# A change to a kernel

A Trainium2 kernel in raw Bass. Each change is traced through the code before it is run; then its result is given, and at the end why.

## The inputs

From the reference program:

~~~python
D_MODEL = 1024
BATCH = 1
SEQ = 512
DEPTH = 2
GRID_W = 64
CTX_LEN = 256
N_EVEN = (DEPTH + 1) // 2
N_ODD = DEPTH // 2
HEAD_DIM = 64
ATTN_HEADS = (D_MODEL // 2) // HEAD_DIM
ATTN_KV_HEADS = ATTN_HEADS // 4
ATTN_GROUP = ATTN_HEADS // ATTN_KV_HEADS
WINDOW = 128
ATTN_BLOCK = 128
ROPE_BASE = 10000.0
HGRN_EXPAND = 128
HGRN_WIDTH = D_MODEL // 2
HGRN_HEADS = HGRN_WIDTH // HGRN_EXPAND
HGRN_DK = HGRN_EXPAND
HGRN_DV = HGRN_EXPAND
CHUNK = 64
RET_HEADS = 4
RET_DK = D_MODEL // RET_HEADS
RET_DV = 2 * RET_DK
RET_BASE = 10000.0
FFN_HIDDEN = -(-8 * D_MODEL // (3 * 256)) * 256
A_Q = ATTN_HEADS * HEAD_DIM
A_KV = ATTN_KV_HEADS * HEAD_DIM
EVEN_PARTS = (('a_q', A_Q), ('a_k', A_KV), ('a_v', A_KV), ('b_q', HGRN_WIDTH), ('b_ff', HGRN_WIDTH),
              ('b_fb', HGRN_WIDTH), ('b_i', HGRN_WIDTH), ('b_g', HGRN_WIDTH))
EVEN_IN = A_Q + 2 * A_KV + 5 * HGRN_WIDTH
EVEN_OUT = A_Q + HGRN_HEADS * HGRN_DV
ODD_OUT = RET_HEADS * RET_DV
EPS = 1e-6
DEPTH_2 = 1
def setup_inputs(seed=0):
    out = dict(first_inputs(seed))
    for name, value in second_inputs(seed + 1).items():
        if name != "x":
            out[name + "_2"] = value
    return out
def setup_inputs(seed=0):
    import zlib
    import numpy as np
    out = dict(_drawn_inputs(seed))
    spreads = {}
    factors = {'norm_g': 4.55,
     'attn_qk_norm_g': 8.0,
     'attn_sink': 8.0,
     'hgrn_out_norm_g': 8.0,
     'hgrn_lb': 8.0,
     'norm_w_2': 7.304,
     'ada_b_2': 8.0,
     'a_log_2': 2.966,
     'dn_norm_w_2': 8.0,
     'final_norm_w_2': 2.786}
    for name, (base, spread) in spreads.items():
        noise = np.random.default_rng([zlib.crc32(name.encode()), seed]).standard_normal(out[name].shape)
        drawn = base * np.exp(spread * noise) if base else spread * noise
        out[name] = jnp.asarray(drawn.astype(out[name].dtype))
    for name, factor in factors.items():
        out[name] = (out[name] * factor).astype(out[name].dtype)
    return out
~~~

## The kernel

This version passes the check below. Parts that the changes do not touch are left out, as marked.

~~~python
from collections import namedtuple
from contextlib import ExitStack
import numpy as np
import concourse.bass as bass
from concourse import mybir
F32 = mybir.dt.float32
F32R = mybir.dt.float32r
U32 = mybir.dt.uint32
ALU = mybir.AluOpType
ACT = mybir.ActivationFunctionType
AX_X = mybir.AxisListType.X
P = 128
D = 1024
DC = D // P
LAT, CTX = 512, 256
TOK = LAT + CTX
# ... lines 17 to 21 left out
GLA_H = 4
DN_H = 8
NEG = -1e30
def constants():
    f = np.float32
# ... lines 27 to 33 stand in the diff
        for i in range(32):
            rot[b + i, b + 32 + i] = -1.0
# ... lines 36 to 39 left out
    inv = f(10000.0) ** (-np.arange(16, dtype=f) / f(16))
    ang = np.concatenate([(tok // 64).astype(f)[:, None] * inv, (tok % 64).astype(f)[:, None] * inv], axis=-1)
    out["axial"] = np.stack([np.tile(np.cos(ang).T, (4, 1)), np.tile(np.sin(ang).T, (4, 1))], 1).astype(f)
    theta = f(1.0) / (f(10000.0) ** np.linspace(0.0, 1.0, P, dtype=f))
# ... lines 44 to 83 left out
    half = np.arange(P) // 64
    chunk = np.arange(5)
    rows = 2 * chunk[None, :, None] + half[:, None, None] == np.arange(10)[None, None, :]
# ... lines 87 to 151 left out
        self.part = part
# ... lines 153 to 159 left out
def wait(eng, sem, count):
    if not isinstance(count, int) or count > 0:
        eng.wait_ge(sem, count)
# ... lines 163 to 179 left out
def program(nc, io):
# ... lines 181 to 187 left out
    with ExitStack() as top:
        def sem(name):
            return top.enter_context(nc.semaphore(name))
        places = {}
        def sb(scope, name, shape, dtype=F32):
            size = -(-int(np.prod(shape[1:])) * 4 // 32) * 32
            at = room.take(size)
            scope.callback(room.give, at, size)
            places[name] = at
            return nc.alloc_sbuf_tensor_at(name, shape, dtype, offset=at)
        def psum(scope, name, shape):
            return scope.enter_context(nc.psum_tensor(name, shape, F32))
        def stage_block():
# ... lines 201 to 207 stand in the diff
        scale_of = sb(top, "scale_of", [P, 2, 2, 2, DC])
        scale_2 = sb(top, "scale_2", [P, DC])
        def cols(name):
            a, b = SMALL[name]
            return small[:, a:b]
        eps_col = cols("eps")
        small_loaded, loaded = sem("vectors_loaded"), sem("inputs_loaded")
# ... lines 215 to 220 left out
        def issue(sp, parity_of, t_expr, src, index, words):
            wait(sp, lo_ready, t_expr - 1)
# ... lines 223 to 262 left out
        def linear(name, x_hi, x_lo, units, evac_act=None, evac_dve=None, source=None, ahead=False,
# ... lines 264 to 270 left out
            with ExitStack() as own:
# ... lines 272 to 341 left out
                def of_pe(pe):
# ... lines 343 to 362 left out
                    def body(t, j, last):
                        if side is not None and "pe" in side:
                            side["pe"](pe, t)
                        hi = w_hi[:, slot_of(j), 0:words].rearrange("p (k n) -> p k n", k=kc)
                        lo = w_lo[:, slot_of(j), 0:words].rearrange("p (k n) -> p k n", k=kc)
# ... lines 368 to 431 left out
        def chain(jobs, acc, ahead=False):
# ... lines 433 to 502 left out
            def of_pe(pe):
                for w in tiles:
                    kc, nt = w.kc, w.words // w.kc
                    hi = w_hi[:, w.index % 2, 0:w.words].rearrange("p (k n) -> p k n", k=kc)
                    lo = w_lo[:, w.index % 2, 0:w.words].rearrange("p (k n) -> p k n", k=kc)
# ... lines 508 to 541 left out
        def share_weight_buffers(scope):
# ... lines 543 to 545 left out
            ring.buffers = [sb(scope, f"shared{shared_scopes[0]}_w_{part}", [P, 2, SLOT], F32R) for part in ("hi", "lo")]
            scope.callback(drop)
        shared_scopes = [0]
        ALL = [(0, LAT), (LAT, CTX)]
        ONLY_LAT = [(0, LAT)]
        def feature_units(segs, nt=256):
# ... lines 552 to 558 stand in the diff
            S = norm_sem
            done = {k: norm_done.get(k, 0) for k in S}
            sums = 1 if beside else DC
            def source(scope):
                if home is not None:
                    squares, rstd, total = home
                    if total is None:
                        total = psum(scope, f"norm{n}_total", [P, 2, 512])
                else:
                    squares = sb(scope, f"norm{n}_squares", [P, 2, T])
                    rstd = sb(scope, f"norm{n}_rstd", [P, T])
                    total = psum(scope, f"norm{n}_total", [P, 2, 512])
                scaled = squares
                def of_act(act, behind_squares=None):
                    for landed_sem, count in inputs:
                        act.wait_ge(landed_sem, count)
                    for c in range(0 if beside else DC):
                        if c >= 2:
                            act.wait_ge(S["summed"], done["summed"] + c - 1)
# ... lines 578 to 587 left out
                def root(act):
                    act.wait_ge(S["summed"], done["summed"] + sums)
                    for b, (s, m, _, _) in enumerate(groups):
                        last = nc.scalar.activation(rstd[:, s:s + m], total[:, b, 0:m], ACT.Sqrt, bias=eps_col,
                                                    scale=1.0 / D)
                    last.then_inc(S["root"], 1)
                def take_hi(act, c):
                    if shifts is not None:
                        shifts["act"](act, c)
                    act.wait_ge(S["scaled"], done["scaled"] + c + 1)
                    if shifts is not None:
                        act.wait_ge(shifts["ready"], c // 4 + 1)
                    for s, m, _, b in groups:
# ... lines 601 to 609 stand in the diff
                            nc.tensor.matmul(total[:, b, 0:m], ones[:], rstd[:, s:s + m], start=True, stop=False)
                        pe.wait_ge(S["squares"], done["squares"] + DC)
                        for b, (s, m, _, _) in enumerate(groups):
                            mm = nc.tensor.matmul(total[:, b, 0:m], ones[:], squares[:, (DC - 1) % 2, s:s + m],
                                                  start=False, stop=True)
                        mm.then_inc(S["summed"], 1)
                    for c in range(0 if beside else DC):
                        pe.wait_ge(S["squares"], done["squares"] + c + 1)
                        for b, (s, m, _, _) in enumerate(groups):
# ... lines 619 to 624 stand in the diff
                    if scales is not None:
                        for c in range(scales_ahead):
                            scales(dve, c)
                        for landed_sem, count in inputs:
                            dve.wait_ge(landed_sem, count)
                    dve.wait_ge(S["root"], done["root"] + 1)
                    nc.vector.reciprocal(rstd[:], rstd[:]).then_inc(S["rstd"], 1)
                    dve.wait_ge(S["rstd"], done["rstd"] + 1)
                    def low(c):
                        dve.wait_ge(S["hi"], done["hi"] + c + 1)
# ... lines 635 to 638 left out
                        last.then_inc(S["lo"], 1)
                    for c in range(DC):
                        if c >= 2:
                            dve.wait_ge(S["lo"], done["lo"] + c - 1)
# ... lines 643 to 648 left out
                        last.then_inc(S["scaled"], 1)
# ... lines 650 to 685 left out
        cut_sem = {"hi": sem("cut_hi"), "lo": sem("cut_lo")}
# ... lines 687 to 693 left out
                        nc.scalar.copy(hi[:, bass.ds(c, 1), :], src[:, bass.ds(c, 1), :]).then_inc(cut_sem["hi"], 1)
                def of_dve(dve):
                    with dve.Fori(0, chunks) as c:
                        dve.wait_ge(cut_sem["hi"], c + (base + 1))
                        nc.vector.tensor_tensor(lo[:, bass.ds(c, 1), :], src[:, bass.ds(c, 1), :],
                                                hi[:, bass.ds(c, 1), :].bitcast(F32), ALU.subtract)\
                            .then_inc(cut_sem["lo"], 1)
                return dict(act=of_act, pe=None, dve=of_dve, ready=cut_sem["lo"], first=base)
# ... lines 702 to 727 left out
                            .then_inc(ffn_sem["hi"], 1)
# ... lines 729 to 731 left out
                        wait(dve, ffn_sem["lo"], t + base)
# ... lines 733 to 736 left out
                        dve.wait_ge(ffn_sem["hi"], t + (base + 1))
# ... lines 738 to 740 left out
                            .then_inc(ffn_sem["lo"], 1)
# ... lines 742 to 746 left out
                    return dict(act=None, pe=None, dve=None, ready=ffn_sem["lo"], first=base)
# ... lines 748 to 752 left out
                                sp.wait_ge(ffn_sem["lo"], base + HALF)
# ... lines 754 to 796 left out
        def add_residual(segs, gates, per_tile, loaded=None, sums=None):
# ... lines 798 to 812 left out
        x_ctx = [None]
# ... lines 814 to 834 left out
        def modulation(tiles, conds, buffer, product, again=False):
# ... lines 836 to 857 left out
            def sum_up(dve, n):
# ... lines 859 to 862 left out
                for i, v in enumerate(whos):
                    wait(dve, mod_summed, sums_before(n) + i)
                    if layer < 2:
                        bias = mod_bias[:, 48 * layer + m:48 * layer + m + 1]
                        out = mods[:, layer, m, v:v + 1]
                    else:
                        bias, out = cols("ada_b")[:, m:m + 1], ada[:, m:m + 1]
# ... lines 870 to 872 left out
            def spread(first, count, over, then=None):
                def part(t):
                    return range(first + count * t // over, first + count * (t + 1) // over)
                def of_sp(sp, t):
                    if first == 0 and t == 0:
                        load_conds(sp)
                    for n in part(t):
                        load(sp, n)
                def of_act(act, t):
                    if first == 0 and t == 0:
                        silu_conds(act)
                def of_dve(dve, t):
                    for n in part(t):
                        sum_up(dve, n)
                    dve.wait_ge(mod_summed, sums_before(part(t).stop))
                    if then is not None and t == over - 1:
                        then(dve)
                return dict(sp=of_sp, act=of_act, dve=of_dve)
            def beside(needed, free, then=None, conds_at=None):
# ... lines 892 to 963 left out
        def group(layer, which, v, first, tokens):
            return (first, tokens, lambda c: scale_of[:, layer, which, v, c:c + 1],
                    lambda c: mods[:, layer, 24 * which + c, v:v + 1])
# ... lines 967 to 995 left out
        x_lat = sb(first_scope, "x_lat_in", [P, DC, LAT])
        x_ctx[0] = sb(first_scope, "x_ctx_in", [P, DC, CTX])
# ... lines 998 to 1007 left out
        sh = {k: sem("shift_" + k) for k in ("conds", "silu", "landed_0", "landed_1", "summed", "copied", "turned", "ready")}
        def shift_pe(pe):
            pe.wait_ge(sh["silu"], 1)
            for half in range(2):
                pe.wait_ge(sh[f"landed_{half}"], 32)
                wait(pe, sh["copied"], half)
# ... lines 1014 to 1016 left out
                mm.then_inc(sh["summed"], 1)
                pe.wait_ge(sh["copied"], half + 1)
                wait(pe, sh["ready"], half)
# ... lines 1020 to 1022 left out
        def shift_act(act, c):
            if c < 2:
                half = c
                act.wait_ge(sh["summed"], half + 1)
                nc.scalar.copy(shift_row[:, half, :], p_shift[0:2, :]).then_inc(sh["copied"], 1)
        def shift_dve(dve, c):
            if c % 4 == 0:
                half = c // 4
                dve.wait_ge(sh["turned"], half + 1)
                bias = mod_bias[:, c:c + 4].rearrange("p (c o) -> p c o", o=1).broadcast_to([P, 4, 2])
                nc.vector.tensor_tensor(mods[:, 0, c:c + 4, :], p_shift_t[:, c:c + 4, :], bias, ALU.add).then_inc(sh["ready"], 1)
        def shift_load(sp, half):
            for part in range(2):
                sp.dma_start(w_shift[half][part][:], io["w_shift"][half][:, 4 * part:4 * part + 4, :])\
# ... lines 1037 to 1040 left out
        with stage_block() as block:
            @block.sync
            def _(sp):
                first_mod["load_conds"](sp)
# ... lines 1045 to 1051 stand in the diff
                    first_mod["load"](sp, n)
                shift_load(sp, 0)
# ... lines 1054 to 1063 left out
        hn = {k: sem("headnorm_" + k) for k in ("tables", "squares", "summed", "root", "rstd", "spread", "normed", "rotated",
# ... lines 1065 to 1079 left out
        def evac_akv(act, t, j, count, res):
            act.wait_ge(unit_done, count(0))
            nc.scalar.copy(qk[:, 4, 0:LAT], res[0][:, 0, :])
            nc.scalar.copy(qk[:, 4, LAT:TOK], res[0][:, 1, 0:CTX]).then_inc(unit_free, 1)
# ... lines 1084 to 1117 left out
        mixed_0 = sb(mix, "mixed_0", [P, DC, TOK])
# ... lines 1119 to 1122 left out
        bound = sb(gla, "hgrn_bound", [P, 6, GLA_H])
        gla_sem = {k: sem("gla_" + k) for k in ("raw", "sigmoid", "silu")}
# ... lines 1125 to 1131 stand in the diff
            def of_dve(dve, t, u, done, out):
                dve.wait_ge(unit_done, done)
# ... lines 1134 to 1172 left out
        with ExitStack() as scope:
            def beside(name, shape, place):
# ... lines 1175 to 1179 left out
            rows = sb(scope, "head_rows", [10, TOK])
# ... lines 1181 to 1191 left out
            with stage_block() as block:
# ... lines 1193 to 1236 left out
                def _(pe):
# ... lines 1238 to 1246 left out
                    def spread(c):
                        pe.wait_ge(hn["rstd"], 2)
                        if c >= 2:
                            pe.wait_ge(hn["normed"], c - 1)
                        for s, m in SEGS:
                            mm = nc.tensor.matmul(p_spread[:, c % 2, s:s + m], part_of_head[:, c, :], rows[:, s:s + m],
                                                  start=True, stop=True)
                        mm.then_inc(hn["spread"], 1)
# ... lines 1255 to 1270 left out
                def _(dve):
                    more = Woven(beside_heads["dve"](dve))
                    a, b = cols("lb")[:, 0:GLA_H], cols("lb")[:, GLA_H:2 * GLA_H]
                    nc.vector.tensor_tensor(bound[:, 0, :], a, b, ALU.max).then_inc(gs["top"], 1)
                    dve.wait_ge(gs["top"], 1)
                    nc.vector.tensor_tensor(bound[:, 1, :], a, bound[:, 0, :], ALU.subtract)
                    nc.vector.tensor_tensor(bound[:, 2, :], b, bound[:, 0, :], ALU.subtract).then_inc(gs["top"], 1)
                    dve.wait_ge(hn["tables"], 80)
                    def normed(c):
# ... lines 1280 to 1316 left out
        with ExitStack() as scope:
# ... lines 1318 to 1320 left out
            total = sb(scope, "attend_total", [P, 4])
            inverse = sb(scope, "attend_inverse", [P, 4])
            p_scores = [psum(scope, f"attend_scores_{g}", [P, 512]) for g in range(2)]
            p_ctx = psum(scope, "attend_ctx_scores", [P, 512])
            p_turned = psum(scope, "attend_turned", [P, 1024])
# ... lines 1326 to 1335 left out
            with stage_block() as block:
# ... lines 1337 to 1393 left out
                def _(dve):
# ... lines 1395 to 1415 left out
                    def normalize(n):
                        dve.wait_ge(aw["exp"], n + 1)
                        nc.vector.reciprocal(inverse[:, n % 4:n % 4 + 1], total[:, n % 4:n % 4 + 1])\
                            .then_inc(aw["reciprocal"], 1)
                        dve.wait_ge(aw["reciprocal"], n + 1)
                        keys = row[:, n % 4, 0:keys_of(n // 8)]
                        nc.vector.tensor_scalar(keys, keys, inverse[:, n % 4:n % 4 + 1], None, ALU.mult)\
                            .then_inc(aw["scaled"], 1)
# ... lines 1424 to 1484 left out
        JOBS = 2 * GLA_H
# ... lines 1486 to 1490 left out
        EO_EARLY = DC - 1
        with ExitStack() as scope:
# ... lines 1493 to 1498 left out
            decay = sb(scope, "hgrn_decay", [P, 2, CH])
# ... lines 1500 to 1505 stand in the diff
            acc1, p_kv = eo_banks[:, early_bank], eo_banks[:, 1 - early_bank]
            p_turned = psum(scope, "hgrn_p_turned", [P, 512])
            p_scores = psum(scope, "hgrn_p_scores", [P, 512])
            p_out = psum(scope, "hgrn_p_out", [P, 2, 512])
# ... lines 1510 to 1514 left out
            def cut_hi(act, c):
                if c == 0:
                    act.wait_ge(unit_done, chained)
                if c >= 4:
                    act.wait_ge(gs["normed"], c - 3)
                nc.scalar.copy(m_hi[:, c, :], mixed_0[:, c, :]).then_inc(cut_sem["hi"], 1)
            def cut_lo(pool, c):
                pool.wait_ge(cut_sem["hi"], c + 1)
                nc.gpsimd.tensor_tensor(m_lo[:, c, :], mixed_0[:, c, :], m_hi[:, c, :].bitcast(F32), ALU.subtract)\
                    .then_inc(cut_sem["lo"], 1)
            def sum_early(pe, u, chunks, of_hi, of_lo):
                w_hi, w_lo = (buf[:, eo_tile % 2, :].rearrange("p (k n) -> p k n", k=DC) for buf in ring.buffers)
                if of_hi:
                    pe.wait_ge(cut_sem["hi"], chunks[-1] + 1)
                    if 0 in chunks:
                        pe.wait_ge(unit_free, chained)
                        if u == 1:
                            pe.wait_ge(gs["states"], JOBS)
                        pe.wait_ge(hi_ready, eo_split + 1)
                        pe.wait_ge(lo_ready, eo_tile + 1)
                if of_lo:
                    pe.wait_ge(cut_sem["lo"], chunks[-1] + 1)
                for k in chunks:
                    for w, x in [(w_hi, m_hi), (w_lo, m_hi)] * of_hi + [(w_hi, m_lo)] * of_lo:
                        for b, (first, m) in enumerate(ALL):
                            nc.tensor.matmul(eo_banks[:, (chained + u) % 2, b, 0:m], w[:, k, u * P:(u + 1) * P],
                                             x[:, k, first:first + m], start=k == 0 and w is w_hi and x is m_hi, stop=False)
# ... lines 1542 to 1564 left out
            def halves(ap):
                return [ap[:, 0:384], ap[:, 384:768]]
            with stage_block() as block:
# ... lines 1568 to 1573 left out
                def _(dve):
                    more = Woven(line0["dve"](dve))
                    def exponents(n):
# ... lines 1577 to 1582 left out
                        if n < JOBS - 1:
                            wait(dve, gs["out"], (n - 1) // 2)
# ... lines 1585 to 1590 left out
                        wait(dve, gs["scores"], n - 1)
# ... lines 1592 to 1601 left out
                    def mask_scores(n):
                        d = n % 2
                        wait(dve, gs["out"], n // 2)
# ... lines 1605 to 1611 left out
                        last.then_inc(gs["masked"], 1)
                    def chain_states(n, first, last):
                        d = n % 2
                        dve.wait_ge(gs["kv"], 2 * n + (1 if first == 0 else 2))
                        for j in range(first, last):
# ... lines 1617 to 1623 left out
                                    .then_inc(gs["link"], 1)
# ... lines 1625 to 1644 stand in the diff
                    exponents(0)
                    for x in range(2):
                        nc.vector.memset(scores[x][:], 0.0)
                    nc.vector.memset(p_scores[:], 0.0).then_inc(gs["zeroed"], 1)
                    dve.wait_ge(gs["zeroed"], 1)
                    more.upto(begin_of[0] - 20)
                    scale_queries(0)
                    for n in range(JOBS):
# ... lines 1653 to 1670 stand in the diff
                    def logarithm(n):
                        act.wait_ge(gs["f"], n + 1)
                        wait(act, gs["turned"], 2 * (n - 1))
                        nc.scalar.activation(k_end[:, n % 2, :], gate_of(n), ACT.Ln).then_inc(gs["ln"], 1)
                        nc.scalar.activation(gate_of(n), gate_of(n), ACT.Identity, scale=-1.0, bias=1.0)\
                            .then_inc(gs["k"], 1)
                    def exponentials(n):
# ... lines 1678 to 1681 left out
                        wait(act, gs["states"], n - 1)
# ... lines 1683 to 1690 left out
                    def copy_turned(n, half):
                        act.wait_ge(gs["turned"], 2 * n + half + 1)
                        wait(act, gs["kv"], 2 * n)
                        nc.scalar.copy(k_end_tok[:, 3 * half:3 * half + 3, :],
                                       p_turned[:, 0:384].rearrange("p (b n) -> p b n", n=P)).then_inc(gs["turned_read"], 1)
                    def square_out(h):
                        act.wait_ge(gs["out"], h + 1)
                        wait(act, gs["normed"], h)
# ... lines 1699 to 1707 stand in the diff
                    more.upto(begin_of[0] - 20)
                    copy_turned(0, 0)
                    copy_turned(0, 1)
                    for n in range(JOBS):
                        more.upto(begin_of[n])
                        if n + 1 < JOBS:
                            logarithm(n + 1)
                            more.upto(step_place(n, "states"))
                            if n == JOBS - 2:
# ... lines 1717 to 1722 left out
                        if n + 1 < JOBS:
                            more.upto(step_place(n, "turn_a"))
                            copy_turned(n + 1, 0)
                            more.upto(step_place(n, "turn_b"))
# ... lines 1727 to 1734 stand in the diff
                        more.upto(step_place(n, "score"))
# ... lines 1736 to 1743 stand in the diff
                    for n in range(JOBS):
                        if n:
# ... lines 1746 to 1748 left out
                        for scaled in (k_end, k_ref):
                            nc.gpsimd.tensor_tensor(scaled[:, n % 2, :], scaled[:, n % 2, :], gate_of(n), ALU.mult)\
# ... lines 1751 to 1755 left out
                def _(pe):
                    more = Woven(line0["pe"](pe))
                    def turn_keys(n, half):
                        pe.wait_ge(gs["k_scaled"], 2 * n + (1 if half == 0 else 2))
                        wait(pe, gs["turned_read"], 2 * n + half)
# ... lines 1761 to 1764 left out
                    def score(n):
# ... lines 1766 to 1768 left out
                        wait(pe, gs["masked"], n)
# ... lines 1770 to 1778 left out
                    def write_states(n, first, last):
                        d = n % 2
                        values, column = values_of(n)
                        pe.wait_ge(gs["turned_read"], 2 * n + 2)
                        wait(pe, gs["link"], n * LINKS + first)
# ... lines 1784 to 1788 left out
                                                  values[part, c // 2, column:column + P], start=True, stop=True)
                        mm.then_inc(gs["kv"], 1)
# ... lines 1791 to 1797 stand in the diff
                            def add_scores(e):
# ... lines 1799 to 1801 left out
                            for c in (2 * b, 2 * b + 1):
                                tok = slice(c * 64, c * 64 + 64)
                                for e in range(2):
                                    j = ORDER[e].index(c)
                                    if j:
                                        nc.tensor.matmul(out[:, c % 2 * 64:c % 2 * 64 + 64], state[e][:, j - 1, :],
# ... lines 1808 to 1818 stand in the diff
                    turn_keys(0, 1)
# ... lines 1820 to 1822 left out
                    for n in range(JOBS):
# ... lines 1824 to 1829 stand in the diff
                        if n == JOBS - 1:
# ... lines 1831 to 1842 stand in the diff
                        more.upto(step_place(n, "out"))
                        if n % 2 == 1:
# ... lines 1845 to 1860 stand in the diff
        x_ctx[0] = sb(ctx_scope, "x_ctx", [P, DC, CTX])
        x_again = sem("x_loaded_again")
        def ffn_mods(scope):
            made = modulation([(0, m, BOTH) for m in range(32, 40)], sb(scope, "conds_b", [P, 2, D])[:],
                              sb(scope, "mod_slots_b", [P, 2, D]), psum(scope, "mod_product_b", [P, D])[:])
            return made["beside"]([0] * 4, [3, 3, 2, 0], scale_ffn)
# ... lines 1867 to 1869 left out
        norm_room = ExitStack()
# ... lines 1871 to 1874 left out
        home_b = (nc.alloc_sbuf_tensor_at("norm_b_squares", [P, 2, TOK], F32, offset=room_at),
                  nc.alloc_sbuf_tensor_at("norm_b_rstd", [P, TOK], F32, offset=room_at + 2 * TOK * 4), ffn_banks)
        sums_b = squares_beside(x_all, ALL, home_b)
        with ExitStack() as scope:
            def last_chunk(scope):
                def of_act(act):
                    nc.scalar.copy(m_hi[:, EO_EARLY, :], mixed_0[:, EO_EARLY, :]).then_inc(cut_sem["hi"], 1)
                def of_dve(dve):
                    dve.wait_ge(cut_sem["hi"], DC)
                    nc.vector.tensor_tensor(m_lo[:, EO_EARLY, :], mixed_0[:, EO_EARLY, :], m_hi[:, EO_EARLY, :].bitcast(F32),
                                            ALU.subtract).then_inc(cut_sem["lo"], 1)
                return dict(act=of_act, pe=None, dve=of_dve, ready=cut_sem["lo"], first=0)
# ... lines 1887 to 1909 left out
        with ExitStack() as scope:
# ... lines 1911 to 1917 stand in the diff
                sp.dma_start(conds_c[0]["at"], io["conds"][:, 0:2, :]).then_inc(conds_landed, 16)
            feed_forward(0, f_hi, f_lo, ALL, add_residual(ALL, [gates_of(0, 1, 0), gates_of(0, 1, 1)], 1), norm_b,
                         None, [gates_and_next, rest_of_next], conds_behind_norm, banks=eo_banks)
        norm_room.close()
# ... lines 1922 to 1924 left out
        k_ctx1 = sb(ret_keys, "ret_k_ctx", [P, DC, CTX])
# ... lines 1926 to 1932 left out
        def x_only(c, s, m):
            return x_lat[:, c, s:s + m]
        with ExitStack() as scope:
            home_d = (sb(scope, "norm_d_squares", [P, 2, LAT]), sb(scope, "norm_d_rstd", [P, LAT]),
# ... lines 1937 to 1943 stand in the diff
                if t < 2:
                    for c in range(4 * t, 4 * t + 4):
                        sums_d["square"](act, c)
                elif t == 2:
                    norm_d["root"](act)
# ... lines 1949 to 2013 left out
        def ret_place(name, shape, at, dtype=F32):
# ... lines 2015 to 2020 left out
        with ExitStack() as scope:
# ... lines 2022 to 2027 left out
            p_scores = psum(scope, "ret_p_scores", [P, 2, 512])
# ... lines 2029 to 2038 left out
                nc.tensor.matmul(p_sum[:], ones[:], rstd[:, h % 2, :], start=True, stop=True).then_inc(rs["summed"], 1)
# ... lines 2040 to 2049 left out
                nc.vector.tensor_tensor(ret_out(h, e), ret_out(h, e), rstd[:, h % 2, :], ALU.mult).then_inc(rs["scaled"], 1)
# ... lines 2051 to 2261 left out
        norm_room = ExitStack()
        home_e = (sb(norm_room, "norm_e_squares", [P, 2, LAT]), sb(norm_room, "norm_e_rstd", [P, LAT]), None)
# ... lines 2264 to 2276 left out
        home_f = (nc.alloc_sbuf_tensor_at("norm_f_squares", [P, 2, LAT], F32, offset=room_at),
                  nc.alloc_sbuf_tensor_at("norm_f_rstd", [P, LAT], F32, offset=room_at + 2 * LAT * 4))
        def sums_of_last():
            made = squares_beside(x_only, ONLY_LAT, home_f)
            made["residual"] = add_residual(ONLY_LAT, [gates_of(1, 1, 0)], 1, None, made)
            return made
# ... lines 2283 to 2289 stand in the diff
        two = ExitStack()
        t_hi = sb(two, "norm_f_hi", [P, DC, LAT], F32R)
        t_lo = sb(two, "norm_f_lo", [P, DC, LAT], F32R)
        NB = LAT // P
        WC = 6
# ... lines 2295 to 2298 left out
        dn = ExitStack()
# ... lines 2300 to 2325 left out
        acc2 = psum(dn, "two_acc", [P, 2, 512])
        banks = [[psum(dn, f"delta_p{a}{b}", [P, LAT]) for b in range(3)] for a in range(2)]
        dc = {k: nc.alloc_semaphore(name="dn_" + k) for k in ("rows", "turned", "columns", "tables", "softplus", "g", "cum",
                                          "ready", "gate", "gate_read")}
        d = {k: nc.alloc_semaphore(name="delta_" + k) for k in (
            "squares", "sums", "roots", "rstd", "unit", "spread", "last", "distances", "exps", "grown", "bg",
            "norms", "turned", "tokens", "grams", "kq", "masked", "lower", "eye", "join", "inverse", "half", "half_read", "step",
            "next", "solved", "solved_read", "seen", "written", "fresh", "stored", "out", "out_read", "y_norms",
# ... lines 2334 to 2340 stand in the diff
                first = SMALL["conv"][0] + 4 * (2 * (pair + 4 * t) + u)
# ... lines 2342 to 2344 left out
                wait(dve, silu_sem, n - 1)
# ... lines 2346 to 2365 left out
        def z_unit(pair):
            def evac(act, t, u, done, out):
                act.wait_ge(unit_done, done)
                wait(act, dc["gate_read"], 2 * (pair - 1) + u + 1)
# ... lines 2370 to 2380 left out
        def ba_unit(act, t, u, done, out):
            act.wait_ge(unit_done, done)
            nc.scalar.copy(ba_rows[:], out[0:2 * DN_H, :]).then_inc(dc["rows"], 1)
# ... lines 2384 to 2426 left out
        with stage_block() as block:
# ... lines 2428 to 2493 left out
            def _(dve):
# ... lines 2495 to 2521 left out
                for p in range(DN_H // 2):
                    more.upto(place(p, "spread"))
                    for a in range(2):
                        h, spread = 2 * p + a, banks[a][2]
                        dve.wait_ge(d["spread"], h + 1)
                        nc.vector.tensor_copy(last_col[a][:], spread[:, P - 1:LAT:P]).then_inc(d["last"], 1)
# ... lines 2528 to 2615 left out
                            nc.gpsimd.tensor_copy(chunks(m[a][:]), over_chunks(ident[:])).then_inc(d["eye"], 1)
# ... lines 2617 to 2635 left out
            def _(pe):
# ... lines 2637 to 2649 left out
                def sums(p):
                    if p < 4:
                        pe.wait_ge(d["squares"], 2 * p + 2)
                    rows = [(2 * a + r, (q_unit, k_unit)[r][a]) for a in range(2) for r in range(2) if p < 4]
# ... lines 2654 to 2775 left out
        def late_sem(name):
            return last_sem.enter_context(nc.semaphore(name))
# ... lines 2778 to 2782 left out
        def in_arena(name, shape, dtype=F32):
# ... lines 2784 to 2796 left out
        total = sb(two, "dil_total", [P, NB, 2 * WC])
# ... lines 2798 to 2812 left out
        rstd = nc.alloc_sbuf_tensor_at("final_rstd", [P, LAT], F32, offset=places["y_b"] + 2 * LAT * 4)
        acc3 = psum(two, "last_acc", [P, 2, 512])
        fg = psum(two, "last_banks", [P, 6, 512])
        p_scores, p_turned, p_mixed, p_out = (fg[:, 0, :], fg[:, 1, :]), fg[:, 2, :], (fg[:, 3, :], fg[:, 4, :]), fg[:, 5, :]
# ... lines 2817 to 3025 left out
                def normalize(j):
                    heads = slice(WC * (j % 2), WC * (j % 2) + WC)
                    dve.wait_ge(dl["mixed"], WC * (j + 1))
                    wait(dve, dl["out"], j - 1)
                    nc.vector.reciprocal(inverse[:, j % 2, :], total[:, j // 2, heads]).then_inc(dl["reciprocal"], 1)
                    dve.wait_ge(dl["reciprocal"], j + 1)
                    nc.vector.tensor_tensor(mixed[:, j % 2, :].rearrange("p (h n) -> p h n", n=64),
                                            p_mixed[j % 2][:, 0:64 * WC].rearrange("p (h n) -> p h n", n=64),
                                            inverse[:, j % 2, :].rearrange("p (h o) -> p h o", o=1).broadcast_to([P, WC, 64]),
                                            ALU.mult).then_inc(dl["normed"], 1)
# ... lines 3036 to 3205 left out
        for half in (0, 1):
# ... lines 3207 to 3227 left out
    io = {k[3:]: nc.dram_tensor(k, a.shape, mybir.dt.from_np(a.dtype), kind="ExternalInput").ap()
          for k, a in arrays.items()}
# ... lines 3230 to 3233 left out
~~~

## The check

Each version is built for the chip and then run in the instruction-level simulator with its race detector on. The run must end, and the outputs must be finite and agree with the reference within bounds. A version can fail by a data race, a semaphore race, a deadlock, NaN or inf, wrong values, a read of memory that it has not written, or a refusal by the build. The simulator fills memory that was never written with NaN and refuses most reads of bytes that still belong to an earlier tile.

## Change 1, to the kernel above

~~~diff
--- before.py
+++ after.py
@@ -27,7 +27,7 @@
     p = np.arange(P)
     out = {}
     out["ident"] = np.eye(P, dtype=f)
-    out["ones"] = np.ones((P, P), f)
+    out["ones"] = np.concatenate([np.ones((P, P), f), np.tile(np.eye(11, dtype=f)[5], (P, 1)), np.zeros((P, 5), f)], axis=1)
     out["ones64"] = np.kron(np.eye(2), np.ones((64, 64))).astype(f)
     rot = np.zeros((P, P), f)
     for b in (0, 64):
@@ -201,7 +201,14 @@
             return nc.Block(no_gpsimd_drain=True)
         small = sb(top, "small", [P, SMALLS])
         ident = sb(top, "ident", [P, P])
-        ones = sb(top, "ones", [P, P])
+        ones_and_row = sb(top, "ones_and_row", [P, P + 16])
+        ones = ones_and_row[:, 0:P]
+        def ones_in_column(r, n):
+            return ones_and_row[:, P + 5 - r:P + 5 - r + n]
+        def on_diagonal(diagonal, rows, n):
+            return nc.vector.tensor_tensor(diagonal.rearrange("p (r n) -> p r n", r=n),
+                                           rows.rearrange("p (o n) -> p o n", o=1).broadcast_to([n, n, P]),
+                                           ident[0:n, 0:n].rearrange("p (r o) -> p r o", o=1).broadcast_to([n, n, P]), ALU.mult)
         stage = sb(top, "stage", [P, 2, SLOT])
         mods = sb(top, "mods", [P, 2, 48, 2])
         ada = sb(top, "ada", [P, 24])
@@ -552,7 +559,8 @@
             return [("F", c, segs) for c in range(0, nt, P)]
         norm_sem = {k: sem("norm_" + k) for k in ("squares", "summed", "root", "rstd", "scaled", "hi", "lo", "added")}
         norms = [0]
-        def norm_split(x_of, groups, hi, lo, inputs=(), scales=None, home=None, shifts=None, scales_ahead=0, beside=False):
+        def norm_split(x_of, groups, hi, lo, inputs=(), scales=None, home=None, shifts=None, scales_ahead=0, beside=False,
+                       hold=None, hold_before=0, hold_behind=0):
             n = norms[0]
             norms[0] += 1
             T = sum(g[1] for g in groups)
@@ -601,9 +609,14 @@
                         last = nc.scalar.activation(hi[:, c, s:s + m], scaled[:, c % 2, s:s + m],
                                                     ACT.Identity, bias=b(c))
                     last.then_inc(S["hi"], 1)
+                def keep_on(times):
+                    for _ in range(times):
+                        unread = total[:, 1, 0:LAT] if hold is None else hold
+                        nc.tensor.matmul(unread, ones[:], x_lat[:, 0, :], start=True, stop=True)
                 def of_pe(pe):
                     for landed_sem, count in inputs:
                         pe.wait_ge(landed_sem, count)
+                    keep_on(hold_before)
                     if beside:
                         pe.wait_ge(S["added"], done["added"] + DC - 2)
                         for b, (s, m, _, _) in enumerate(groups):
@@ -619,6 +632,7 @@
                             mm = nc.tensor.matmul(total[:, b, 0:m], ones[:], squares[:, c % 2, s:s + m],
                                                   start=c == 0, stop=c == DC - 1)
                         mm.then_inc(S["summed"], 1)
+                    keep_on(hold_behind)
                     if shifts is not None:
                         shifts["pe"](pe)
                 def of_dve(dve):
@@ -1045,7 +1059,7 @@
                 sp.dma_start(conds_t[:], io["conds_t"]).then_inc(sh["conds"], 16)
                 first_mod["load"](sp, 0)
                 first_mod["load"](sp, 1)
-                sp.dma_start(ones[:], io["ones"]).then_inc(loaded, 16)
+                sp.dma_start(ones_and_row[:], io["ones"]).then_inc(loaded, 16)
                 sp.dma_start(x_lat[:], io["x"]).then_inc(loaded, 16)
                 sp.dma_start(x_ctx[0][:], io["ctx"]).then_inc(ctx_loaded, 16)
                 for n in range(2, MOD_SLOTS):
@@ -1125,7 +1139,7 @@
         gs = {k: sem("hgrn_" + k) for k in ("tables", "zeroed", "top", "bound_exp", "bound", "f", "ln", "k", "cum", "dist",
                                            "exp", "q_scaled", "k_scaled", "turned", "turned_read", "scores", "masked",
                                            "kv", "link", "exponents_read", "states", "out", "squares", "summed", "root",
-                                           "rstd", "scaled", "normed")}
+                                           "rstd", "apart", "spread", "scaled", "normed")}
         WIDE = [("F", c, [(s, 384)]) for c in (0, P) for s in (0, 384)]
         TOKENS = [("T", slice(b * P, (b + 1) * P), 0, 256) for b in range(TOK // P)]
         def forget_unit(h):
@@ -1500,6 +1514,8 @@
             scores = [sb(scope, f"hgrn_scores_{x}", [P, CH, 64]) for x in range(2)]
             k_end_tok = sb(scope, "hgrn_k_end_tok", [P, CH // 2, P])
             rstd = sb(scope, "hgrn_rstd", [P, TOK])
+            ROWS = TOK // P
+            rows = sb(scope, "hgrn_rows", [ROWS, P])
             tri64 = sb(scope, "tri64", [P, 2, 64])
             warm = sb(scope, "hgrn_warm", [P, JOBS])
             early_bank = ring.unit % 2
@@ -1625,20 +1641,20 @@
                             dve.wait_ge(gs["link"], n * LINKS + j + 1)
                         if last == LINKS:
                             nc.vector.engine_nop().then_inc(gs["states"], 1)
-                    def normalize(h):
-                        dve.wait_ge(gs["root"], 2 * h + 2)
-                        for half in range(2):
-                            part = halves(rstd)[half]
-                            nc.vector.reciprocal(part, part).then_inc(gs["rstd"], 1)
-                        for half in range(2):
-                            part = halves(rstd)[half]
-                            dve.wait_ge(gs["rstd"], 2 * h + half + 1)
-                            last = nc.vector.scalar_tensor_tensor(part, p_out[:, half, 0:384], cols("hgrn_g"), part,
-                                                                  ALU.mult, ALU.mult)
-                        last.then_inc(gs["scaled"], 1)
-                        dve.wait_ge(gs["scaled"], h + 1)
+                    def invert(h):
+                        dve.wait_ge(gs["root"], h + 1)
+                        nc.vector.reciprocal(rows[:], rows[:]).then_inc(gs["rstd"], 1)
+                        dve.wait_ge(gs["rstd"], h + 1)
+                        on_diagonal(rstd[0:ROWS, :], rows[:], ROWS).then_inc(gs["apart"], 1)
+                    def scale_out(h, half, spread_in):
                         dve.wait_ge(gla_sem["silu"], 2 * h + 2)
-                        nc.vector.tensor_tensor(mixed_0[:, 4 + h, :], mixed_0[:, 4 + h, :], rstd[:], ALU.mult)\
+                        dve.wait_ge(gs["spread"], 2 * h + half + 1)
+                        nc.vector.scalar_tensor_tensor(halves(rstd)[half], halves(mixed_0[:, 4 + h, :])[half], cols("hgrn_g"),
+                                                       spread_in[:, 0:384], ALU.mult, ALU.mult).then_inc(gs["scaled"], 1)
+                    def gate_out(h):
+                        dve.wait_ge(gs["scaled"], 2 * h + 2)
+                        nc.vector.tensor_tensor(mixed_0[:, 4 + h, :].rearrange("p (b n) -> p b n", b=2), p_out[:, :, 0:384],
+                                                rstd[:].rearrange("p (b n) -> p b n", b=2), ALU.mult)\
                             .then_inc(gs["normed"], 1)
                     dve.wait_ge(gs["bound"], 3)
                     dve.wait_ge(gs["tables"], 32)
@@ -1653,18 +1669,27 @@
                         more.upto(begin_of[n])
                         if n + 1 < JOBS:
                             exponents(n + 1)
+                        with_norm = n % 2 == 1 and n >= 3
+                        if with_norm:
+                            invert(n // 2 - 1)
                         mask_scores(n)
                         more.upto(step_place(n, "states"))
                         chain_states(n, 0, 8)
+                        if with_norm:
+                            scale_out(n // 2 - 1, 0, p_turned)
                         more.upto(step_place(n, "states_2"))
                         chain_states(n, 8, LINKS)
                         if n % 2 == 1 and n >= 3:
-                            normalize(n // 2 - 1)
+                            scale_out(n // 2 - 1, 1, p_turned)
+                            gate_out(n // 2 - 1)
                         if n + 1 < JOBS:
                             more.upto(step_place(n, "score"))
                             scale_queries(n + 1)
                     more.rest()
-                    normalize(GLA_H - 1)
+                    invert(GLA_H - 1)
+                    scale_out(GLA_H - 1, 0, p_turned)
+                    scale_out(GLA_H - 1, 1, p_scores)
+                    gate_out(GLA_H - 1)
                 @block.scalar
                 def _(act):
                     more = Woven(line0["act"](act))
@@ -1699,9 +1724,9 @@
                         for half in range(2):
                             last = nc.scalar.activation(halves(rstd)[half], p_out[:, half, 0:384], ACT.Square)
                         last.then_inc(gs["squares"], 1)
-                    def root(h, half):
-                        act.wait_ge(gs["summed"], 2 * h + half + 1)
-                        nc.scalar.activation(halves(rstd)[half], p_turned[:, 0:384], ACT.Sqrt, bias=eps_col,
+                    def root(h):
+                        act.wait_ge(gs["summed"], h + 1)
+                        nc.scalar.activation(rows[:], p_turned[0:ROWS, 384:512], ACT.Sqrt, bias=eps_col[0:ROWS],
                                              scale=1.0 / P).then_inc(gs["root"], 1)
                     logarithm(0)
                     exponentials(0)
@@ -1727,8 +1752,7 @@
                             copy_turned(n + 1, 1)
                         if n and n % 2 == 0:
                             more.upto(step_place(n, "out"))
-                            root(n // 2 - 1, 0)
-                            root(n // 2 - 1, 1)
+                            root(n // 2 - 1)
                         if n == JOBS - 2:
                             cut_hi(act, 4)
                             cut_hi(act, 5)
@@ -1736,8 +1760,7 @@
                     more.rest()
                     cut_hi(act, 6)
                     square_out(GLA_H - 1)
-                    root(GLA_H - 1, 0)
-                    root(GLA_H - 1, 1)
+                    root(GLA_H - 1)
                 @block.gpsimd
                 def _(pool):
                     more = Woven(line0["pool"](pool))
@@ -1791,7 +1814,7 @@
                     def sum_out(h):
                         pe.wait_ge(gs["masked"], 2 * h + 2)
                         pe.wait_ge(gs["states"], 2 * h + 2)
-                        wait(pe, gs["scaled"], h)
+                        wait(pe, gs["normed"], h)
                         values, column = values_of(2 * h)
                         for b in range(TOK // P):
                             out = p_out[:, b // 3, (b % 3) * P:(b % 3) * P + P]
@@ -1808,11 +1831,17 @@
                                                          sums_of(2 * h + e)[:, tok], start=False, stop=False)
                             mm = add_scores(1)
                         mm.then_inc(gs["out"], 1)
-                    def sum_squares(h, half):
+                    def sum_squares(h):
                         pe.wait_ge(gs["squares"], h + 1)
-                        wait(pe, gs["root"], 2 * h + half)
-                        nc.tensor.matmul(p_turned[:, 0:384], ones[:], halves(rstd)[half], start=True, stop=True)\
-                            .then_inc(gs["summed"], 1)
+                        wait(pe, gs["root"], h)
+                        for r in range(ROWS):
+                            mm = nc.tensor.matmul(p_turned[0:ROWS, 384:512], ones_in_column(r, ROWS), rstd[:, r * P:r * P + P],
+                                                  start=r == 0, stop=r == ROWS - 1)
+                        mm.then_inc(gs["summed"], 1)
+                    def spread(h, half, spread_out):
+                        pe.wait_ge(gs["apart"], h + 1)
+                        nc.tensor.matmul(spread_out[:, 0:384], ones[0:ROWS], rstd[0:ROWS, 384 * half:384 * half + 384],
+                                         start=True, stop=True).then_inc(gs["spread"], 1)
                     more.upto(begin_of[0] - 16)
                     turn_keys(0, 0)
                     more.upto(begin_of[0] - 8)
@@ -1824,6 +1853,10 @@
                         more.upto(step_place(n, "states"))
                         write_states(n, 0, 8)
                         more.upto(step_place(n, "states_2"))
+                        with_norm = n % 2 == 1 and n >= 3
+                        if with_norm:
+                            pe.wait_ge(gs["turned_read"], 2 * n + 2)
+                            spread(n // 2 - 1, 0, p_turned)
                         if n == JOBS - 2:
                             more.rest()
                             sum_early(pe, 0, range(4), True, False)
@@ -1831,12 +1864,15 @@
                             sum_early(pe, 0, range(4, 6), True, False)
                             sum_early(pe, 0, range(4), False, True)
                         write_states(n, 8, LINKS)
+                        if with_norm:
+                            pe.wait_ge(gs["scaled"], 2 * (n // 2) - 1)
+                            spread(n // 2 - 1, 1, p_turned)
                         if n == JOBS - 1:
                             sum_early(pe, 0, range(4, 6), False, True)
                             sum_early(pe, 1, range(6), True, True)
                         if n + 1 < JOBS:
                             more.upto(step_place(n, "turn_a"))
-                            wait(pe, gs["root"], 2 * ((n + 1) // 2) - 2)
+                            wait(pe, gs["scaled"], 2 * ((n - 1) // 2))
                             turn_keys(n + 1, 0)
                             more.upto(step_place(n, "turn_b"))
                             turn_keys(n + 1, 1)
@@ -1844,17 +1880,18 @@
                         if n % 2 == 1:
                             sum_out(n // 2)
                         elif n:
-                            pe.wait_ge(gs["turned_read"], 2 * n + 4)
-                            sum_squares(n // 2 - 1, 0)
-                            sum_squares(n // 2 - 1, 1)
+                            sum_squares(n // 2 - 1)
                         if n + 1 < JOBS:
                             more.upto(step_place(n, "score"))
                             score(n + 1)
                     more.rest()
-                    sum_squares(GLA_H - 1, 0)
-                    sum_squares(GLA_H - 1, 1)
-                    for u in range(2):
-                        sum_early(pe, u, range(6, EO_EARLY), True, True)
+                    sum_squares(GLA_H - 1)
+                    sum_early(pe, 0, range(6, EO_EARLY), True, True)
+                    pe.wait_ge(gs["scaled"], 2 * (GLA_H - 1))
+                    pe.wait_ge(gs["masked"], JOBS)
+                    spread(GLA_H - 1, 0, p_turned)
+                    spread(GLA_H - 1, 1, p_scores)
+                    sum_early(pe, 1, range(6, EO_EARLY), True, True)
         gla.close()
         normed_scope.close()
         x_lat = sb(top, "x_lat", [P, DC, LAT])
@@ -1911,7 +1948,8 @@
             f_hi = sb(scope, "norm_b_hi", [P, DC, TOK], F32R)
             f_lo = sb(scope, "norm_b_lo", [P, DC, TOK], F32R)
             norm_b = norm_split(x_all, [group(0, 1, 0, 0, LAT), group(0, 1, 1, LAT, CTX)], f_hi, f_lo,
-                                home=home_b, beside=True)
+                                home=home_b, beside=True, hold=psum(norm_room, "norm_b_unread", [P, 512])[:],
+                                hold_before=2, hold_behind=9)
             conds_c[0] = dict(at=nc.alloc_sbuf_tensor_at("conds_c", [P, 2, D], F32, offset=room_at)[:])
             def conds_behind_norm(sp):
                 sp.wait_ge(norm_sem["lo"], norm_done["lo"])
@@ -1937,7 +1975,8 @@
                       psum(scope, "norm_d_total", [P, 1, 512]))
             c_hi = sb(scope, "norm_c_hi", [P, DC, CTX], F32R)
             c_lo = sb(scope, "norm_c_lo", [P, DC, CTX], F32R)
-            norm_c = norm_split(lambda c, s, m: x_ctx[0][:, c, s:s + m], [group(1, 0, 1, 0, CTX)], c_hi, c_lo)
+            norm_c = norm_split(lambda c, s, m: x_ctx[0][:, c, s:s + m], [group(1, 0, 1, 0, CTX)], c_hi, c_lo,
+                                hold_before=3, hold_behind=4)
             sums_d = squares_beside(x_only, ONLY_LAT, home_d)
             norm_d = norm_split(x_only, [group(1, 0, 0, 0, LAT)], n1_hi, n1_lo, home=home_d, beside=True)(scope)
             def norm_d_act(act, t):
@@ -2283,7 +2322,8 @@
         with ExitStack() as scope:
             f_hi = sb(scope, "norm_e_hi", [P, DC, LAT], F32R)
             f_lo = sb(scope, "norm_e_lo", [P, DC, LAT], F32R)
-            norm_e = norm_split(x_only, [group(1, 1, 0, 0, LAT)], f_hi, f_lo, home=home_e, beside=True)
+            norm_e = norm_split(x_only, [group(1, 1, 0, 0, LAT)], f_hi, f_lo, home=home_e, beside=True,
+                                hold_behind=8)
             feed_forward(1, f_hi, f_lo, ONLY_LAT, add_residual(ONLY_LAT, [gates_of(1, 1, 0)], 1), norm_e, block_2,
                          sums=sums_of_last())
         norm_room.close()
@@ -2334,7 +2374,8 @@
             "y_scaled", "y_done")}
         norm_f = norm_split(
             x_only, [(0, LAT, lambda c: scale_2[:, c:c + 1], lambda c: ada[:, c:c + 1])], t_hi, t_lo,
-            home=(*home_f, banks[0][0][:].rearrange("p (o n) -> p o n", o=1)), beside=True)(dn)
+            home=(*home_f, banks[0][0][:].rearrange("p (o n) -> p o n", o=1)), beside=True, hold=banks[0][1][:],
+            hold_behind=6)(dn)
         def conv_unit(pair):
             def evac(dve, t, u, done, out):
                 n = 6 * pair + 2 * t + u
~~~

### Trace

1. The hunks in order:
 - `ones` becomes `[P, 144]`, with `ones_in_column` and `on_diagonal` added.
 - `norm_split` gains `hold`, `hold_before` and `hold_behind`, with `keep_on` matmuls into an unread PSUM region.
 - The DMA now fills `ones_and_row`.
 - Semaphores `apart` and `spread` are new, and so is the buffer `rows` `[6, 128]`.
 - DVE `normalize` splits into `invert`, `scale_out` and `gate_out`, reordered inside the job loop.
 - ACT `root` runs once per head, from `p_turned[0:6, 384:512]`.
 - PE: `sum_out` waits on `normed`. `sum_squares` writes `p_turned[0:6, 384:512]`. `spread` writes 384 columns of `p_turned` or `p_scores`. The `turned_read` wait before `sum_squares` is gone.
 - The tail is reordered.
 - Hold arguments are passed for norms b, c, e and f.

2. Constant. The width is 128 + 11 + 5 = 144 = P + 16, and the lone one sits in column 133. `ones_in_column(r, 6)` starts at 133 - r. For r = 0 it covers 133..138 with the one at index 0; for r = 5 it covers 128..133 with the one at index 5. Matmul r therefore adds column sums of tokens 128r.. into row r and zeros into the other rows. `start` on r = 0 clears the bits and the rest accumulate. One DMA still adds 16 to `loaded`, so counts stand.

3. Arithmetic. `root` gives `rows[r, n]` = sqrt(mean + eps) and `invert` takes the reciprocal. `on_diagonal` writes `rstd[0:6, 768]` with row r kept only in block r. `ones[0:6]` as stationary operand has 6 rows and 128 columns, so `spread` gives every partition the reciprocal of its token. `scale_out` multiplies by `mixed_0` and `hgrn_g`, and `gate_out` multiplies by `p_out`. The product equals the old one. `scale_out` and `gate_out` each have one PSUM tensor input, which is legal.

4. Does a wait cycle appear? At n = 3, PE `spread(0, 0)` needs `apart` 1. DVE posts it after `root` 1, and ACT issued that root at n = 2 after PE `sum_squares(0)`. DVE `scale_out(0, 0)` needs `spread` 1, issued after `write_states(3, 0, 8)`. PE `write_states(3, 8, ...)` needs eight links, which DVE posts before `scale_out(0, 0)`. `spread(0, 1)` needs `scaled` 1, then `gate_out(0)` gives `normed` 1 for `sum_out(1)`. At n = 7, h = 2: `scaled` 5, then 6. Tail: h = 3 needs `scaled` 6, `masked` 8 and `apart` 4, all reachable. No cycle is visible.

5. Is `rstd` overwritten early? `on_diagonal` follows `root`, which follows `summed`, so the squares have been read. `scale_out` half 0 writes columns 0..383 after the first spread, while the second spread reads 384..767. `square_out(h+1)` comes after `wait(act, gs["normed"], h+1)`. `rows` is reused only beyond that chain. This closes.

6. `p_turned` columns 0..383 for spreads. At n = 3 PE waits for `turned_read` 8, so both key copies of job 3 have been taken. `turn_keys(4, 0)` then waits `scaled >= 2 * ((3 - 1) // 2)` = 2, both DVE reads done. At n = 7 the wait before the spread is 16. `p_scores` in the tail waits for `masked` 8. These close.

7. `sum_squares` in the loop. Take n = 2. PE issues `turn_keys(3, 0)`, then `turn_keys(3, 1)`, whose wait is `turned_read >= 2*3 + 1` = 7, so only half 0 has been copied. Then comes `sum_squares(0)`. The old version first waited `turned_read >= 2n + 4` = 8, the completion of `copy_turned(3, 1)`. That line is removed.

8. Do the remaining waits cover that copy? They are `squares >= 1` and `root >= 0`. On ACT, `copy_turned(n + 1, 0)` and `copy_turned(n + 1, 1)` are contiguous in the listing apart from `more.upto`, and the `root` call follows them. No `square_out` stands between or after in the printed loop, so its call lies in the left-out lines before the copies, or earlier. `squares` 1 therefore precedes `copy_turned(3, 1)` on ACT and says nothing of its end. The woven `more.upto(step_place(n, "out"))` carries waits for units of another matmul; no printed line ties it to this copy.

9. What meets? ACT reads `p_turned[:, 0:384]` on all 128 partitions; PE writes `p_turned[0:6, 384:512]`. `p_turned` is `[P, 512]` fp32, exactly one 2 KiB bank, and partitions 0..5 lie in quadrant 0. The bytes are disjoint, so values alone would survive. The Trainium skill's PSUM page, however, says that a TensorE write and a ScalarE read in one bank and quadrant collide even on disjoint columns, and asks for a semaphore by bank rather than by address. The copy begins only once `turned` 8 arrives from `turn_keys(3, 1)`, and `sum_squares` is the next PE work, so the overlap is likely in time. The same holds at n = 4 and n = 6.

10. Does this kernel guard banks elsewhere? `shift_pe` has `wait(pe, sh["ready"], half)` after `sh["copied"]`, although `shift_dve` reads `p_shift_t[:, c:c + 4, :]` for separate halves. That fits a guard by bank. The tail `sum_squares(3)` is covered, since `write_states(7, ...)` waited for `turned_read` 16. The finding is confined to the loop.

11. `keep_on`. norms c and e have one group and a total of two banks, so bank 1 is unread. norm_f uses `banks[0][1]` `[P, 512]`. norm_b gets its own bank. The total of PSUM banks live there cannot be formed, since lines 1871 to 1874 and the later modulation are left out. `x_lat[:, 0, :]` was written in an earlier stage block; the block's own barrier is not printed. No conflict is shown.

12. Weighing. Arithmetic, wait counts and byte lifetimes hold as far as printed. The ranked fault is the dropped `turned_read` wait, which leaves the PE write of the sums unordered with the ACT read of the same bank at n = 2, 4 and 6. The PSUM count of norm_b is a lesser, undecided risk. The forecast is a PSUM bank conflict, a data race.

Verdict before the run: it fails with a data race (chance of passing: 27 in 100).

### Result

The version failed with a data race.

~~~text
PsumBankConflict: PSUM bank conflict (core 0): Activation READ(hgrn_p_turned) and the earlier PE WRITE(hgrn_p_turned) both use PSUM bank 4, partitions 0-31, and nothing orders them: the earlier instruction is PE instruction #1885 and engine Activation is only synchronized with PE instructions through #1875.
Prior Instruction I-4720 :  PE Matmult out=[dt.float32@hgrn_p_turned_set+384:[[512, 6], [1, 128]]] in=[dt.float32@hgrn_rstd_3396_set+640:[[768, 128], [1, 128]], dt.float32@ones_and_row_51_set+128:[[144, 128], [1, 6]]] start_tensor_calc=False stop_tensor_calc=True tile_size=(128, 32) tile_position=(0, 0)  update:S[hgrn_summed]++1
Current Instruction I-3984 : ACT TensorCopy wait:S[hgrn_kv]>=6 out=[dt.float32@hgrn_k_end_tok_3395_set+384:[[768, 128], [1, 384]]] in=[dt.float32@hgrn_p_turned_set:[[512, 128], [1, 384]]]  update:S[hgrn_turned_read]++1
~~~

## Trying a fix

Steps 7 to 9 found this fault. PE #1885 is the r = 5 matmul of `sum_squares(0)` at n = 2; the ACT copy, `hgrn_kv` >= 6 and output +384, is `copy_turned(3, 1)`. The removed `turned_read >= 8` wait must return before the sums, as must its n = 4 and 6 cases.

~~~diff
--- before.py
+++ after.py
@@ -1881,4 +1881,5 @@
                             sum_out(n // 2)
                         elif n:
+                            pe.wait_ge(gs["turned_read"], 2 * n + 4)
                             sum_squares(n // 2 - 1)
                         if n + 1 < JOBS:
~~~

The wait puts every loop `sum_squares` behind both key copies of job n + 1, at counts 8, 12 and 16. ACT posts these before `root`, after PE has issued both turns, so no cycle appears. Later writes to `p_turned` stay behind `scaled` or `apart`, and the tail is covered. What remains is what the first fault may have hidden: the early `keep_on` reads of `x_lat`. Chance of passing: 87 in 100.

The patched version deadlocked.

~~~text
DeadlockException: Deadlock detected!
simulate(): machine quiescent with 13 timeline(s) still parked — deadlock:
  Core 0: ACT waits for PE, PE waits for ACT.
  The program has branches, so an instruction said to be still to come may never run.
  Core 0: ACT is stuck at I-4058 (EventSemaphore, just before kernel.py:1719): hgrn_turned (Sem171) is 12 and must be >= 13. PE I-5159 (Matmult, kernel.py:1786) would add 1, but comes 27 instructions after I-5127, where PE is stuck; 3 more instructions would add to it.
  Core 0: PE is stuck at I-5127 (Matmult, kernel.py:535): unit_read (Sem107) is 60 and must be >= 61. ACT I-6255 (Activation, kernel.py:738) would add 1, but comes 109 instructions after I-4058, where ACT is stuck; 249 more instructions would add to it.
[cut]
~~~

### A second try, on top of the first

The bank conflict is gone, and a deadlock that it hid shows. `hgrn_turned` 12 below 13 puts ACT at `copy_turned(6, 0)`, so at n = 5 and past its work up to `turn_a`. PE, in a woven `chain` matmul, lacks `unit_read` 61; the ACT adder named, I-6255, belongs to a later stage, so the missing read is likely a woven DVE one. The change put DVE `scale_out(1, 0)` before `more.upto(step_place(n, "states_2"))`, where `normalize` stood behind it. That call waits for `silu` 4 and `spread` 3, while PE issues `spread(1, 0)` only behind its own `states_2` work. The DVE report is cut, so which wait holds DVE is open. Both are served by moving `scale_out` half 0 to where `normalize` waited, also at n = 3 and 7.

~~~diff
--- before.py
+++ after.py
@@ -1676,9 +1676,8 @@
                         more.upto(step_place(n, "states"))
                         chain_states(n, 0, 8)
-                        if with_norm:
-                            scale_out(n // 2 - 1, 0, p_turned)
                         more.upto(step_place(n, "states_2"))
                         chain_states(n, 8, LINKS)
                         if n % 2 == 1 and n >= 3:
+                            scale_out(n // 2 - 1, 0, p_turned)
                             scale_out(n // 2 - 1, 1, p_turned)
                             gate_out(n // 2 - 1)
~~~

DVE can now serve its woven reads up to `states_2` before it needs a spread. PE then issues `spread(1, 0)` and the last state writes; DVE links them, posts `scaled` 3, and PE goes on to `spread(1, 1)`. Counts and buffers stay unchanged. The risk is in the left-out weave: a `silu` that comes only behind `turn_a` would still close a cycle, and the `keep_on` matmuls have yet to be reached. Chance of passing: 72 in 100.

The patched version passed the check.

The run confirms that the two patches together end without a conflict or a deadlock; it was not run on a chip. The wait cures the race, and the move breaks the deadlock. That the missing read was DVE's, and that DVE stood in `scale_out`, was inferred, since the DVE report is cut and the woven lines are left out. The passing run bears out the place of the call, but does not show which of its two waits, `silu` or `spread`, held DVE. Given up is the chance for DVE's half 0 to run ahead of its woven work and the last state links. The spreads and the smaller sums stay.

## Why change 1 failed

The rule that decides the race is on the Trainium skill's PSUM page: two engines on one bank and quadrant must be ordered, disjoint columns included. Before the change, `pe.wait_ge(gs["turned_read"], 2 * n + 4)` gave that order. The page measured the collision error and wrong reads for a TensorE write against a ScalarE read. A chip would be harmed whenever the two overlap in time; not run.

The runs showed a second fault, a deadlock at n = 5. Its rule is that an engine has to finish what another engine's earlier work needs before it waits for that engine's later work. PE runs `more.upto(step_place(n, "states_2"))` before `spread`. The changed DVE code waited in `scale_out` half 0 for that spread and for `silu`, before its own `more.upto` to the same place. The old `normalize` made its `silu` wait behind that place and needed no `spread`. Which of the two waits held DVE rests on left-out lines.

The trace in hindsight. Steps 7 to 9 decided the first result, and they hold except for one phrase. In step 9, "the next PE work" is unproven, since `more.upto(step_place(n, "out"))` stands between the key turn and the sums.

Step 4 asked the right question but left out the woven work, so "No cycle is visible" did not cover the order of DVE's `scale_out` half 0 and its `more.upto(step_place(n, "states_2"))`. The run with only the wait restored deadlocked at n = 5, and the patched version, which moves that call, ended. The forecast of the race was right, but a second fault stood behind it.

Step 11 left the PSUM space of `norm_b_unread` and the early reads of `x_lat` open. The patched version passed with every hold matmul in place, which settles both for the check.

To carry over. When a result moves to unused columns of a PSUM tile, keep the wait for other engines' reads and writes in the same bank and quadrant unless another wait implies it: disjoint columns there still collide. When a step gains a wait on another engine, trace the woven work on both engines before placing it.
